# Reversed column order in the shared GEMM helper, and the decode block-selection path widened from 120 to 128 gathered rows

A Trainium2 kernel in Tile, reviewed for correctness before it was run.

## The reference

~~~python
import math
import jax, jax.numpy as jnp
from jax import lax
import numpy as np
D_MODEL = 2048
BATCH = 1
SEQ = 256
DEPTH = 2
DEC_BATCH = 8
DEC_SEQ = 1
PAST_LEN = 2048
PAGE_SIZE = 128
HEAD_DIM = 128
N_A = DEPTH // 2
N_B = DEPTH - N_A
D_A = 3 * D_MODEL // 4
N_HEADS = D_A // HEAD_DIM
N_KV = 4
GROUP = N_HEADS // N_KV
MEM_HEADS = 4
MEM_W = MEM_HEADS * HEAD_DIM
D_MIX = D_A + MEM_W
N_MEM = 256
D_FF = 128 * ((8 * D_MODEL // 3 + 127) // 128)
CONV_W = 3
CMP_STRIDE = 16
CMP_LEN = 2 * CMP_STRIDE
SEL_BLOCK = 64
TOPK = 16
WINDOW = 512
WIN_QBLOCK = 128
SEL_Q_CHUNK = 32
N_BRANCH = 3
N_KV_KINDS = 4
ALPHA = (2 * DEPTH) ** 0.25
BETA = (8 * DEPTH) ** -0.25
LN_EPS = 1e-5
NEG_INF = -1e30
FORCE_SCORE = 1e9
kernel_name = 'yoco_shortconv_nsa_decoder_step'
def layer_norm(x, g, b):
    xf = x.astype(jnp.float32)
    mu = xf.mean(-1, keepdims=True)
    var = jnp.square(xf - mu).mean(-1, keepdims=True)
    return ((xf - mu) * lax.rsqrt(var + LN_EPS)).astype(x.dtype) * g + b
def masked_softmax(s, mask, axis=-1):
    s = jnp.where(mask, s.astype(jnp.float32), NEG_INF)
    return jnp.where(mask, jax.nn.softmax(s, axis=axis), 0.0)
def causal_conv(v, w, prev):
    T = v.shape[1]
    full = jnp.concatenate([prev, v], axis=1)
    out = w[0] * full[:, 0:T]
    for i in range(1, CONV_W):
        out = out + w[i] * full[:, i:i + T]
    return out, full[:, T:]
def mem_attention(qm, mem_k, mem_v):
    B, T = qm.shape[:2]
    q = qm.reshape(B, T, MEM_HEADS, HEAD_DIM) * HEAD_DIM ** -0.5
    s = jnp.einsum('bthd,bmhd->bthm', q, mem_k)
    p = jax.nn.softmax(s.astype(jnp.float32), axis=-1).astype(mem_v.dtype)
    return jnp.einsum('bthm,bmhd->bthd', p, mem_v).reshape(B, T, MEM_W)
def compress_blocks(rows, pos_emb, w):
    B, T = rows.shape[:2]
    nh = T // CMP_STRIDE
    halves = rows[:, :nh * CMP_STRIDE].reshape(B, nh, CMP_STRIDE, N_KV, HEAD_DIM)
    first = jnp.einsum('bnsgd,sde->bnge', halves[:, :-1], w[:CMP_STRIDE])
    second = jnp.einsum('bnsgd,sde->bnge', halves[:, 1:], w[CMP_STRIDE:])
    pos_term = jnp.einsum('ld,lde->e', pos_emb, w)
    return first + second + pos_term
def to_sel_blocks(rows):
    B, T = rows.shape[:2]
    n = -(-T // SEL_BLOCK)
    rows = jnp.pad(rows, ((0, 0), (0, n * SEL_BLOCK - T), (0, 0), (0, 0)))
    return rows.reshape(B, n, SEL_BLOCK, N_KV, HEAD_DIM).transpose(0, 3, 1, 2, 4)
def key_side(k_cmp_rows, v_cmp_rows, k_sel_rows, v_sel_rows, cmp_pos, w_cmp):
    return (compress_blocks(k_cmp_rows, cmp_pos[0], w_cmp[0]),
            compress_blocks(v_cmp_rows, cmp_pos[1], w_cmp[1]),
            to_sel_blocks(k_sel_rows), to_sel_blocks(v_sel_rows))
def prompt_window_bands(k_rows, v_rows):
    T = k_rows.shape[1]
    nb = T // WIN_QBLOCK
    band = jnp.arange(nb)[:, None] * WIN_QBLOCK + jnp.arange(WINDOW + WIN_QBLOCK)[None, :]
    pad = ((0, 0), (WINDOW, 0), (0, 0), (0, 0))
    wk = jnp.pad(k_rows, pad)[:, band]
    wv = jnp.pad(v_rows, pad)[:, band]
    return (wk, wv, band - WINDOW)
def selected_attention(qg, idx, valid, qpos, sel_kb, sel_vb):
    B, T = qg.shape[:2]
    qc = math.gcd(T, SEL_Q_CHUNK)
    nc = T // qc
    def chunks(a):
        return jnp.moveaxis(a.reshape((B, nc, qc) + a.shape[2:]), 1, 0)
    bi = jnp.arange(B)[:, None, None, None]
    gi = jnp.arange(N_KV)[None, None, :, None]
    offs = jnp.arange(SEL_BLOCK)
    def one(args):
        q_c, idx_c, val_c, pos_c = args
        kg = sel_kb[bi, gi, idx_c]
        vg = sel_vb[bi, gi, idx_c]
        s = jnp.einsum('bqgrd,bqgkld->bqgrkl', q_c, kg)
        kpos = idx_c[..., None] * SEL_BLOCK + offs
        mask = val_c[..., None] & (kpos <= pos_c[None, :, None, None, None])
        p = masked_softmax(s, mask[:, :, :, None], axis=(-2, -1)).astype(vg.dtype)
        return jnp.einsum('bqgrkl,bqgkld->bqgrd', p, vg)
    out = lax.map(one, (chunks(qg), chunks(idx), chunks(valid), qpos.reshape(nc, qc)))
    return jnp.moveaxis(out, 0, 1).reshape(qg.shape)
def window_attention(qg, win_k, win_v, win_kpos, qpos):
    B, T = qg.shape[:2]
    nb = win_k.shape[1]
    qb = qg.reshape(B, nb, T // nb, N_KV, GROUP, HEAD_DIM)
    qp = qpos.reshape(nb, T // nb)[:, :, None]
    kp = win_kpos[:, None, :]
    mask = (kp <= qp) & (kp > qp - WINDOW) & (kp >= 0)
    s = jnp.einsum('bnqgrd,bnkgd->bnqgrk', qb, win_k)
    p = masked_softmax(s, mask[None, :, :, None, None, :]).astype(win_v.dtype)
    return jnp.einsum('bnqgrk,bnkgd->bnqgrd', p, win_v).reshape(qg.shape)
def nsa_mixer(q, gate, cmp_k, cmp_v, sel_kb, sel_vb, win_k, win_v, win_kpos, qpos):
    B, T = q.shape[:2]
    qg = q.reshape(B, T, N_KV, GROUP, HEAD_DIM) * HEAD_DIM ** -0.5
    n_cmp = cmp_k.shape[1]
    cmp_start = jnp.arange(n_cmp) * CMP_STRIDE
    cmask = (cmp_start + CMP_LEN - 1)[None, :] <= qpos[:, None]
    s = jnp.einsum('btgrd,bngd->btgrn', qg, cmp_k)
    p_cmp = masked_softmax(s, cmask[None, :, None, None, :])
    o_cmp = jnp.einsum('btgrn,bngd->btgrd', p_cmp.astype(cmp_v.dtype), cmp_v)
    n_slc = sel_kb.shape[2]
    slc_start = jnp.arange(n_slc) * SEL_BLOCK
    overlap = ((cmp_start[:, None] <= slc_start[None, :] + SEL_BLOCK - 1)
               & (cmp_start[:, None] + CMP_LEN - 1 >= slc_start[None, :])).astype(jnp.float32)
    imp = jnp.einsum('btgrn,nj->btgj', p_cmp, overlap)
    blk = jnp.arange(n_slc)[None, :]
    cur = (qpos // SEL_BLOCK)[:, None]
    elig = slc_start[None, :] <= qpos[:, None]
    forced = (blk == 0) | (blk == cur) | (blk == cur - 1)
    score = jnp.where(forced[None, :, None, :], FORCE_SCORE,
                      jnp.where(elig[None, :, None, :], imp, -FORCE_SCORE))
    _, idx = lax.top_k(score, min(TOPK, n_slc))
    valid = jnp.take_along_axis(jnp.broadcast_to(elig[None, :, None, :], score.shape), idx, axis=-1)
    o_sel = selected_attention(qg, idx, valid, qpos, sel_kb, sel_vb)
    o_win = window_attention(qg, win_k, win_v, win_kpos, qpos)
    g = jax.nn.sigmoid(gate.astype(jnp.float32)).astype(q.dtype).reshape(B, T, N_BRANCH, N_KV, GROUP)[..., None]
    o = g[:, :, 0] * o_cmp + g[:, :, 1] * o_sel + g[:, :, 2] * o_win
    return o.reshape(B, T, N_HEADS * HEAD_DIM)
def layer_tail(x, l, y_tok, qm, mem_k, mem_v, ffn_prev, ln_g, ln_b, w_o, w_up, ffn_conv_w, w_down):
    y = jnp.concatenate([y_tok, mem_attention(qm, mem_k, mem_v)], axis=-1) @ w_o[l]
    x = layer_norm(ALPHA * x + y, ln_g[l, 0], ln_b[l, 0])
    up = x @ w_up[l]
    z, new_prev = causal_conv(up[..., :D_FF], ffn_conv_w[l], ffn_prev)
    f = (jax.nn.silu(z) * up[..., D_FF:]) @ w_down[l]
    x = layer_norm(ALPHA * x + f, ln_g[l, 1], ln_b[l, 1])
    return x, new_prev
def a_layers(x, mem_k, mem_v, conv_prev, ffn_prev, ln_g, ln_b, w_in_a, conv_a_w, w_o, w_up, ffn_conv_w, w_down):
    conv_states, ffn_states = [], []
    for l in range(N_A):
        p = x @ w_in_a[l]
        u, b_gate, c_gate, qm = (p[..., :D_A], p[..., D_A:2 * D_A], p[..., 2 * D_A:3 * D_A], p[..., 3 * D_A:])
        c, cs = causal_conv(c_gate * u, conv_a_w[l], conv_prev[l])
        x, fs = layer_tail(x, l, b_gate * c, qm, mem_k[l], mem_v[l], ffn_prev[l],
                           ln_g, ln_b, w_o, w_up, ffn_conv_w, w_down)
        conv_states.append(cs)
        ffn_states.append(fs)
    return x, conv_states, ffn_states
def b_layers(x, qpos, keys, mem_k, mem_v, ffn_prev, ln_g, ln_b, w_in_b, w_o, w_up, ffn_conv_w, w_down):
    hq = N_HEADS * HEAD_DIM
    hg = hq + N_BRANCH * N_HEADS
    ffn_states = []
    for j in range(N_B):
        l = N_A + j
        p = x @ w_in_b[j]
        y_tok = nsa_mixer(p[..., :hq], p[..., hq:hg], *keys, qpos)
        x, fs = layer_tail(x, l, y_tok, p[..., hg:], mem_k[l], mem_v[l], ffn_prev[l],
                           ln_g, ln_b, w_o, w_up, ffn_conv_w, w_down)
        ffn_states.append(fs)
    return x, ffn_states
def setup_inputs(seed: int = 0) -> dict:
    key = jax.random.key(seed)
    ks = jax.random.split(key, 24)
    f32 = jnp.float32
    def nrm(k, shape, scale=1.0):
        return jax.random.normal(k, shape, f32) * scale
    n_pages = PAST_LEN // PAGE_SIZE
    n_pool = (5 * DEC_BATCH * n_pages + 3) // 4
    wb = min(WINDOW, PAST_LEN)
    page_table = jax.random.permutation(ks[7], n_pool)[:DEC_BATCH * n_pages].reshape(DEC_BATCH, n_pages).astype(jnp.int32)
    d_in_a = 3 * D_A + MEM_W
    d_in_b = N_HEADS * HEAD_DIM + N_BRANCH * N_HEADS + MEM_W
    return {
        'x_prompt': nrm(ks[0], (BATCH, SEQ, D_MODEL)),
        'x_sample': nrm(ks[1], (DEC_BATCH, DEC_SEQ, D_MODEL)),
        'cache_kv': nrm(ks[2], (n_pool, PAGE_SIZE, N_KV_KINDS, N_KV, HEAD_DIM)),
        'cache_win': nrm(ks[3], (DEC_BATCH, wb, 2, N_KV, HEAD_DIM)),
        'cache_mem': nrm(ks[4], (DEPTH, DEC_BATCH, N_MEM, 2, MEM_HEADS, HEAD_DIM)),
        'state_conv_mix': nrm(ks[5], (N_A, DEC_BATCH, CONV_W - 1, D_A)),
        'state_conv_ffn': nrm(ks[6], (DEPTH, DEC_BATCH, CONV_W - 1, D_FF)),
        'page_table': page_table,
        'mem_prompt': nrm(ks[8], (BATCH, N_MEM, D_MODEL)),
        'ln_g': 1.0 + nrm(ks[9], (DEPTH, 2, D_MODEL), 0.02),
        'ln_b': nrm(ks[10], (DEPTH, 2, D_MODEL), 0.02),
        'w_in_a': nrm(ks[11], (N_A, D_MODEL, d_in_a), D_MODEL ** -0.5),
        'conv_a_w': nrm(ks[12], (N_A, CONV_W, D_A), CONV_W ** -0.5),
        'w_in_b': nrm(ks[13], (N_B, D_MODEL, d_in_b), D_MODEL ** -0.5),
        'w_o': nrm(ks[14], (DEPTH, D_MIX, D_MODEL), D_MIX ** -0.5 * BETA),
        'w_mem_kv': nrm(ks[15], (DEPTH, D_MODEL, 2 * MEM_W), D_MODEL ** -0.5),
        'w_up': nrm(ks[16], (DEPTH, D_MODEL, 2 * D_FF), D_MODEL ** -0.5),
        'ffn_conv_w': nrm(ks[17], (DEPTH, CONV_W, D_FF), CONV_W ** -0.5),
        'w_down': nrm(ks[18], (DEPTH, D_FF, D_MODEL), D_FF ** -0.5 * BETA),
        'w_kv_shared': nrm(ks[19], (D_MODEL, 6 * N_KV * HEAD_DIM), D_MODEL ** -0.5),
        'cmp_pos': nrm(ks[20], (2, CMP_LEN, HEAD_DIM), 0.1),
        'w_cmp': nrm(ks[21], (2, CMP_LEN, HEAD_DIM, HEAD_DIM), (CMP_LEN * HEAD_DIM) ** -0.5),
    }
def reference(x_prompt, x_sample, cache_kv, cache_win, cache_mem, state_conv_mix, state_conv_ffn, page_table,
              mem_prompt, ln_g, ln_b, w_in_a, conv_a_w, w_in_b, w_o, w_mem_kv, w_up, ffn_conv_w, w_down,
              w_kv_shared, cmp_pos, w_cmp):
    B, T = x_prompt.shape[:2]
    mem_kv = jnp.einsum('bmd,lde->lbme', mem_prompt, w_mem_kv).reshape(DEPTH, B, N_MEM, 2, MEM_HEADS, HEAD_DIM)
    zeros_mix = jnp.zeros((N_A, B, CONV_W - 1, D_A), x_prompt.dtype)
    zeros_ffn = jnp.zeros((DEPTH, B, CONV_W - 1, D_FF), x_prompt.dtype)
    h_p, conv_p, ffn_pa = a_layers(x_prompt, mem_kv[:, :, :, 0], mem_kv[:, :, :, 1], zeros_mix, zeros_ffn,
                                   ln_g, ln_b, w_in_a, conv_a_w, w_o, w_up, ffn_conv_w, w_down)
    kv_p = (h_p @ w_kv_shared).reshape(B, T, 6, N_KV, HEAD_DIM)
    keys_p = key_side(kv_p[:, :, 0], kv_p[:, :, 1], kv_p[:, :, 2], kv_p[:, :, 3], cmp_pos, w_cmp) \
        + prompt_window_bands(kv_p[:, :, 4], kv_p[:, :, 5])
    y_prompt, ffn_pb = b_layers(h_p, jnp.arange(T), keys_p, mem_kv[:, :, :, 0], mem_kv[:, :, :, 1], zeros_ffn,
                                ln_g, ln_b, w_in_b, w_o, w_up, ffn_conv_w, w_down)
    DB, DS = x_sample.shape[:2]
    past_len = page_table.shape[1] * cache_kv.shape[1]
    wb = cache_win.shape[1]
    qpos_s = past_len + jnp.arange(DS)
    h_s, conv_s, ffn_sa = a_layers(x_sample, cache_mem[:, :, :, 0], cache_mem[:, :, :, 1], state_conv_mix,
                                   state_conv_ffn, ln_g, ln_b, w_in_a, conv_a_w, w_o, w_up, ffn_conv_w, w_down)
    kv_s = (h_s @ w_kv_shared).reshape(DB, DS, 6, N_KV, HEAD_DIM)
    rows = [jnp.concatenate([cache_kv[page_table, :, i].reshape(DB, past_len, N_KV, HEAD_DIM), kv_s[:, :, i]], axis=1)
            for i in range(N_KV_KINDS)]
    win = jnp.concatenate([cache_win, kv_s[:, :, 4:]], axis=1)
    win_kpos = (past_len - wb + jnp.arange(wb + DS))[None, :]
    keys_s = key_side(rows[0], rows[1], rows[2], rows[3], cmp_pos, w_cmp) \
        + (win[:, None, :, 0], win[:, None, :, 1], win_kpos)
    y_sample, ffn_sb = b_layers(h_s, qpos_s, keys_s, cache_mem[:, :, :, 0], cache_mem[:, :, :, 1], state_conv_ffn,
                                ln_g, ln_b, w_in_b, w_o, w_up, ffn_conv_w, w_down)
    return (y_prompt, y_sample,
            kv_p[:, :, :N_KV_KINDS], kv_p[:, max(T - WINDOW, 0):, 4:], mem_kv, jnp.stack(conv_p),
            jnp.stack(ffn_pa + ffn_pb),
            kv_s[:, :, :N_KV_KINDS], win[:, -wb:], jnp.stack(conv_s), jnp.stack(ffn_sa + ffn_sb))
_drawn_inputs = setup_inputs
def setup_inputs(seed=0):
    import zlib
    import numpy as np
    out = dict(_drawn_inputs(seed))
    spreads = {}
    factors = {'cmp_pos': 3.139}
    for name, (base, spread) in spreads.items():
        noise = np.random.default_rng([zlib.crc32(name.encode()), seed]).standard_normal(out[name].shape)
        drawn = base * np.exp(spread * noise) if base else spread * noise
        out[name] = __import__('jax').numpy.asarray(drawn.astype(out[name].dtype))
    for name, factor in factors.items():
        out[name] = (out[name] * factor).astype(out[name].dtype)
    return out
~~~

## The kernel before

This version passed the check below.

Parts that the change does not touch are left out, as marked.

~~~python
from collections import deque
from contextlib import ExitStack
import numpy as np
import concourse.bass as bass
import concourse.tile as tile
from concourse import mybir
F32 = mybir.dt.float32
F32R = mybir.dt.float32r
I32 = mybir.dt.int32
BF16 = mybir.dt.bfloat16
AF = mybir.ActivationFunctionType
OP = mybir.AluOpType
AX = mybir.AxisListType
PSUM = bass.MemoryType.PSUM
D, TP, DB, T = 2048, 256, 8, 264
KT = D // 128
DA, NH, NKV, GRP = 1536, 12, 4, 3
DFF, FT = 5504, 43
NMEM, MH = 256, 4
PARTS = [(0, 16), (16, 16), (32, 11)]
ALPHA = 4.0 ** 0.25
EPS = 1e-5
SCALE = 128.0 ** -0.5
NEG = -1e30
# ... lines 25 to 115 left out
CLAY = {}
def make_consts():
    parts = []
    def add(name, a):
        a = np.asarray(a, np.float32).reshape(128, -1)
        CLAY[name] = (sum(x.shape[1] for x in parts), a.shape[1])
# ... lines 122 to 146 left out
    add("slot", np.tile(np.arange(13), (128, 1)))
# ... lines 148 to 161 left out
CONSTS, GATES = make_consts()
class K:
    def __init__(self, ctx, tc, a):
        self.tc, self.nc, self.a = tc, tc.nc, a
        pool = lambda name, **kw: ctx.enter_context(tc.tile_pool(name=name, bufs=1, **kw))
# ... lines 167 to 173 left out
    def phase(self, name):
        return self.tc.tile_pool(name=name, bufs=1, reuse_waits="tile")
    def view(self, t, shape):
        n = int(np.prod(shape[1:]))
        t = t[:, 0:n]
# ... lines 179 to 182 left out
    def big(self, shape, dt=F32, name="big"):
        return self.view(self.p.tile([128, KT * T], dt, name=name, tag="big", bufs=7), shape)
    def acc(self, n=T):
        return self.pp.tile([128, 512], F32, name="acc", tag="acc", bufs=5)[:, 0:n]
    def aux(self, shape=(128, 512)):
        return self.view(self.pp.tile([128, 512], F32, name="aux", tag="aux", bufs=3), shape)
    def row(self, dt=F32, name="row"):
        return self.p.tile([128, T], dt, name=name, tag="row", bufs=6)
    def s2(self, shape, name="s2", dt=F32):
        n = 512 * 4 // (2 if dt == BF16 else 4)
        return self.view(self.p.tile([128, n], dt, name=name, tag="s2", bufs=4), shape)
    def idle(self, tag, shape, name):
        return self.view(self.p.tile([128, 512], F32, name=name, tag=tag, bufs=3), shape)
    def sm(self, shape, name="sm", dt=F32):
        return self.view(self.p.tile([128, 16], dt, name=name, tag="sm", bufs=12), shape)
# ... lines 198 to 226 left out
    def arrive(self, us, gen=1.1):
        free = self.now - 12.0
        if len(self.used) >= self.slots:
            free = max(free, self.used[-self.slots])
        self.bus = max(self.bus, free) + us
# ... lines 232 to 262 left out
    def fetch(self, past=False):
        nc = self.nc
        while len(self.ready) < 3:
            if not self.raw:
                if past and self.blocks and self.blocks[0] is None:
                    self.blocks.popleft()
                if not self.blocks or self.blocks[0] is None:
                    return
                flat, off, n, m = self.blocks.popleft()
                raw = self.view(self.p.tile([128, 1024], F32, name="wr", tag="wr", bufs=3), [128, n, m])
                src = flat[off:off + 128 * n * m].rearrange("(p n m) -> p n m", p=128, n=n)
                for part in ([slice(0, 1), slice(1, 2)] if self.first_load else [slice(0, n)]):
                    self.last_load = nc.sync.dma_start(raw[:, part], src[:, part]).ins
                self.first_load = False
                self.raw += [raw[:, i] for i in range(n)]
                self.bus = max(self.bus, self.now - 4.0) + 0.0029 * n * m / 2
            r = self.raw.pop(0)
            hi = self.p.tile([128, 512], F32R, name="wh", tag="wh", bufs=3)[:, 0:r.shape[1]]
            lo = self.p.tile([128, 512], F32R, name="wl", tag="wl", bufs=3)[:, 0:r.shape[1]]
            self.split(hi, lo, r)
            self.ready.append((hi, lo))
    def take(self):
        self.fetch(past=not self.ready)
        return self.ready.pop(0)
    def mm3(self, out, wh, wl, xh, xl, start, stop):
        mm = self.nc.tensor.matmul
        mm(out, wh, xh, start=start, stop=False)
        mm(out, wh, xl, start=False, stop=False)
        mm(out, wl, xh, start=False, stop=stop)
    def gemm(self, groups, xh, xl, evac, n=T, pre=None, tail=2, wide=False):
        for gi, (xs, ms) in enumerate(groups):
            accs = [self.aux([128, n]) if wide and j == 3 else self.acc(n) for j in range(ms)]
            last = len(xs) - (tail if gi == len(groups) - 1 else 2)
            def mm(j, u, w):
                s = slice(j * 128, j * 128 + 128)
                self.mm3(accs[j], w[0][:, s], w[1][:, s], xh[:, xs[u]], xl[:, xs[u]], u == 0, u == len(xs) - 1)
            for u in range(last):
                if pre:
                    pre(gi, u)
                w = self.take()
                for j in range(ms):
                    mm(j, u, w)
                if self.later and u >= 3:
                    v, scale, c = self.later.pop(0)
                    self.nc.vector.scalar_tensor_tensor(v, v, scale, c, op0=OP.mult, op1=OP.subtract)
                yield 0.33 * ms
            us = range(last, len(xs))
            if pre:
                for u in us:
                    pre(gi, u)
            if len(us) == 1:
                w = self.take()
                for j in range(ms):
                    mm(j, last, w)
                self.fetch()
                for j in range(ms):
                    evac(gi, j, accs[j])
            else:
                self.fetch()
                ws = [self.ready.pop(0) for _ in us]
                for j in range(ms):
                    if j < ms - 2:
                        for u, w in zip(us, ws):
                            mm(j, u, w)
                    else:
                        if j == max(ms - 2, 0):
                            for u, w in zip(us[:-1], ws):
                                for i in range(j, ms):
                                    mm(i, u, w)
                        mm(j, us[-1], ws[-1])
                    evac(gi, j, accs[j])
            yield 0.33 * ms * len(us)
    def split(self, hi, lo, src):
        self.nc.scalar.copy(hi, src)
        self.nc.vector.tensor_sub(lo, src, hi)
    def setup(self):
        nc, p, a = self.nc, self.p, self.a
        self.ident = p.tile([128, 128], F32, name="ident")
        nc.gpsimd.dma_start(self.ident, a["ident"])
        self.eps = p.tile([128, 1], F32, name="eps")
        nc.vector.memset(self.eps, EPS)
        self.o_all = p.tile([128, 128], F32, name="o_all")
        nc.vector.memset(self.o_all, 1.0 / D)
        self.ln = p.tile([128, 2, 2, 2, KT], F32, name="ln")
        nc.gpsimd.dma_start(self.ln, a["ln"])
        self.cwa = p.tile([128, 3, 12], F32, name="cwa")
        nc.gpsimd.dma_start(self.cwa, a["cw_a"])
    def load_split(self, src, n, whole=False):
        nc = self.nc
        h = self.big([128, KT, n], F32R, name="xh")
        l = self.big([128, KT, n], F32R, name="xl")
        full = self.big([128, KT, n], name="xraw") if whole else None
        def load(s, c, queue=nc.sync):
            queue.dma_start(full[:, s:s + c], src[:, s:s + c])
        def part(s, c=2):
            if whole:
                raw = full[:, s:s + c]
            else:
                raw = self.s2([128, c, n], "xraw")
                nc.sync.dma_start(raw, src[:, s:s + c])
            self.split(h[:, s:s + c], l[:, s:s + c], raw)
        return h, l, load, part
    def mem_k(self, l, mk, mh, ml, pre=None):
        nc = self.nc
        def evac(g, m, ps):
            nc.scalar.copy(mk[:, m], ps)
        yield from self.gemm([(range(KT), 4)], mh, ml, evac, n=NMEM, pre=pre)
        nc.sync.dma_start(self.a["o_mk"][l], mk)
    def mem_v(self, l, mv, mh, ml, pre=None):
        nc = self.nc
        accs = [self.acc(512) for _ in range(2)]
        for k in range(KT):
            if pre:
                pre(0, k)
            wh, wl = self.take()
            for j in range(2):
                s = slice(j * 128, j * 128 + 128)
                mm = nc.tensor.matmul
                mm(accs[j], mh[:, k, s], wh, start=k == 0, stop=False)
                mm(accs[j], ml[:, k, s], wh, start=False, stop=False)
                mm(accs[j], mh[:, k, s], wl, start=False, stop=k == KT - 1)
            yield 1.3
        self.fetch()
        for j in range(2):
            nc.vector.tensor_copy(mv[:, j], accs[j])
        nc.sync.dma_start(self.a["o_mv"][l], mv)
    def mem_load(self, l, kv, b4):
        t = self.big([128, 4, 1024], name="mkvt")
        def load():
            for j in range(4):
                with self.tc.issue_after(self.last_load):
                    self.nc.sync.dma_start(t[:, j], self.a["mkv"][l, kv, b4][:, j])
                yield 0.0, 2.0
        return t, load()
    def mem_att(self, l, qm, mk, mv, yh, yl, keys=(), prompt=lambda: True):
        nc, a = self.nc, self.a
        qd = self.row(name="qmd")[:, 0:256].rearrange("p (b h i) -> p b h i", b=DB, h=MH)
        nc.vector.memset(qd, 0.0)
        for b in range(DB):
            nc.vector.tensor_copy(qd[:, b, :, b], qm[:, :, TP + b])
        def put(s, cols, src):
            if yl is None:
                nc.scalar.copy(yh[:, s, cols], src)
            else:
                self.split(yh[:, s, cols], yl[:, s, cols], src)
        ps = self.aux([128, 256])
        for b4 in range(2):
            if keys:
                kt = keys[b4]
            else:
                kt, load = self.mem_load(l, 0, b4)
# ... lines 414 to 592 left out
    def w_out(self, l, yh, yl, x, side=None, pre=None):
        s = self.ln_begin()
        def before(g, u):
# ... lines 596 to 598 left out
            if pre:
                pre(g, u)
        def evac(g, j, ps):
            self.ln_add(s, 4 * g + j, ps, ALPHA)
        ks = [12, 13, 14, 15] + list(range(12))
# ... lines 604 to 608 left out
    def ffn_body(self, l, s0, side):
        nc, a, p = self.nc, self.a, self.q2
        cw = p.tile([128, 3, FT], F32, name="cwf")
        nc.sync.dma_start(cw, a["cw_f"][l])
        st = p.tile([128, FT, 2, DB], F32, name="stf")
        nc.sync.dma_start(st, a["st_f"][l])
        nc.sync.dma_start(a["o_cf1"][l], st[:, :, 1])
        dec = p.tile([128, FT, DB], F32, name="dec")
        tmp = self.s2([128, FT, DB], "dtmp")
        bc = lambda i: cw[:, i, :, None].to_broadcast([128, FT, DB])
        cs = p.tile([128, FT, 10], F32, name="csf")
# ... lines 620 to 639 left out
        def up(part):
# ... lines 641 to 644 left out
            pairs = [[j for j in (j0 + i, j0 + i + 1) if j < j0 + n] for i in range(0, n, 2)]
            def evac(g, m, ps):
                js = pairs[g]
                if m < len(js):
# ... lines 649 to 659 left out
        def down(part):
            gh, gl = gs.pop(part)
            def evac(g, j, ps):
                m = 4 * g + j
                if part == 0:
# ... lines 665 to 696 left out
    def mixer_a(self, xh, xl, mk, mv):
        nc, a, p = self.nc, self.a, self.q2
        qm = p.tile([128, MH, T], F32, name="qm", bufs=1)
        yh = self.big([128, KT, T], F32R, name="yh")
        yl = self.big([128, KT, T], F32R, name="yl")
        st = p.tile([128, 12, 2, DB], F32, name="sta")
        nc.gpsimd.dma_start(st, a["st_a"])
        nc.gpsimd.dma_start(a["o_cm1"], st[:, :, 1])
        dec = p.tile([128, 12, DB], F32, name="deca")
        tmp = p.tile([128, 12, DB], F32, name="tmpa")
# ... lines 707 to 710 left out
        cs = p.tile([128, 12, 10], F32, name="csa")
        hold = {}
        cw = self.cwa
        def q_evac(g, m, ps):
            nc.scalar.activation(qm[:, m], ps, AF.Copy, scale=SCALE)
        def evac(g, m, ps):
            i, kind = divmod(4 * g + m, 3)
            if kind == 0:
# ... lines 719 to 741 left out
    def page_index(self):
# ... lines 743 to 745 left out
        self.ik = p.tile([128, 128], I32, name="ik")
# ... lines 747 to 749 left out
        self.iv = p.tile([128, 2, DB], I32, name="iv")
# ... lines 751 to 756 left out
        self.val = p.tile([128, 2, 32], F32, name="val")
        nc.vector.scalar_tensor_tensor(self.val, pj, 8.0, self.cst("jg")[:, None, :].to_broadcast([128, 2, 32]),
                                       op0=OP.mult, op1=OP.add)
        self.mask = p.tile([128, 2, 128], BF16, name="mask")
# ... lines 761 to 764 left out
        self.tri = p.tile([128, 30, 30], BF16, name="tri")
# ... lines 766 to 768 left out
    def idx(self, shape, name):
        return self.p.tile([128, 512], I32, name=name, tag="s2", bufs=4)[:, 0:shape[1]]
# ... lines 771 to 793 left out
    def decode_queries(self):
        nc, a, p = self.nc, self.a, self.q
        qT = self.qT
        qd = self.q2.tile([128, 96], F32, name="qd")
        nc.vector.tensor_copy(qd.rearrange("p (b h) -> p h b", h=NH), qT[:, 0:NH, TP:T])
        qw = self.q2.tile([128, 3080], F32, name="qw")
# ... lines 800 to 802 left out
        for l0 in range(0, 32, 8):
            w = self.view(self.p.tile([128, 1024], F32, name="wkt", tag="wr", bufs=3), [128, 8, 128])
# ... lines 805 to 813 left out
        qz = p.tile([128, DB, NKV, 32], F32, name="qz")
# ... lines 815 to 819 left out
    def gates(self):
# ... lines 821 to 829 left out
        self.gd = p.tile([128, 3, 2], F32, name="gd")
# ... lines 831 to 833 left out
        self.gn = p.tile([128, DB], F32, name="gn")
# ... lines 835 to 838 left out
        self.gq = p.tile([128, 2, 36], F32, name="gq")
# ... lines 840 to 842 left out
    def kv_begin(self):
        p = self.q
        self.kvn = p.tile([128, 512], F32, name="kvn")
        self.vnew = self.dram.tile([DB, 512], F32, name="vnew")
        self.kwd = p.tile([128, 4, DB], F32, name="kwd")
        self.ksd = p.tile([128, 4, DB], F32, name="ksd")
        self.kc = p.tile([128, 128], F32, name="kc")
        self.vcz = p.tile([128, 4, 128], F32, name="vcz")
        self.kvst = p.tile([128, 4, T], F32, name="kvst")
        self.pos = p.tile([128, 3, 128], F32, name="pos")
    def kv_group(self, i, xh, xl):
        nc, a = self.nc, self.a
        st = self.kvst
# ... lines 856 to 860 left out
        def pre(g, u):
            if i < 2 and u == 12:
                box["w"] = self.big([128, 32, 128], name="wnat")
                nc.gpsimd.dma_start(box["w"], a["wV" if i else "wK"])
        def evac(g, m, ps):
            nc.scalar.copy(st[:, m], ps)
            if i in (2, 3):
# ... lines 868 to 918 left out
    def cmp_k(self, b, S):
        nc, a = self.nc, self.a
        ps = self.aux([128, 128])
        for ph in range(2):
            kt = self.big([128, 8, 4, 16, 8], name="kct")
            for j in range(8):
                c = b * 16 + ph * 8 + j
                nc.gpsimd.indirect_dma_start(
                    out=kt[:, j].rearrange("p g s n -> p (g s n)"), out_offset=None, in_=a["kcmp"],
                    in_offset=bass.IndirectOffsetOnAxis(ap=self.ik[:, c:c + 1], axis=0))
            yield self.arrive(7.5, 8.3)
            for s in range(16):
                for g in range(4):
                    c = s * 192 + (b * 4 + g) * 6
                    nc.tensor.matmul(ps[32 * g:32 * g + 8, ph * 64:ph * 64 + 64].rearrange("p (j n) -> p j n", n=8),
                                     self.qw[:, c:c + 8], kt[:, :, g, s], start=s == 0, stop=s == 15)
            yield 2.9
            self.consumed()
        for g in range(4):
            q = slice(32 * g, 32 * g + 8)
            (nc.vector.tensor_copy if g % 2 else nc.scalar.copy)(S[q, b % 4, 1:129], ps[q])
    def new_S(self):
        S = self.q.tile([128, 4, 130], F32, name="S", bufs=2)
        self.nc.vector.memset(S, 0.0)
        return S
    def cmp_softmax(self, hf, S):
# ... lines 945 to 948 left out
        for j in range(4):
            m = slice(24 - 8 * j, 152 - 8 * j)
            qz = self.qz[:, 4 * hf + j].rearrange("p g c -> p (g c)")
            nc.tensor.matmul(ps[:, j], qz, self.pos[:, 1], start=True, stop=False)
            nc.tensor.matmul(ps[:, j], self.cst("a0")[:, m], S[:, j, 1:129], start=False, stop=False)
            nc.tensor.matmul(ps[:, j], self.cst("ap")[:, m], S[:, j, 2:130], start=False, stop=False)
            nc.tensor.matmul(ps[:, j], self.cst("am")[:, m], S[:, j, 0:128], start=False, stop=True)
        t = self.s2([128, 4, 128], "pc")
        nc.vector.tensor_add(t, ps, self.cst("dm")[:, None, :].to_broadcast([128, 4, 128]))
        st = self.sm([128, 3, 4], "st")
        nc.vector.reduce_max(st[:, 0], t, axis=AX.X)
        nc.vector.tensor_sub(t, t, st[:, 0, :, None].to_broadcast([128, 4, 128]))
        nc.scalar.activation(t, t, AF.Exp)
        nc.vector.reduce_sum(st[:, 1], t, axis=AX.X)
        nc.vector.reciprocal(st[:, 2], st[:, 1])
        nc.vector.tensor_mul(st[:, 2], st[:, 2], self.cst("rmask"))
        nc.vector.tensor_mul(t, t, st[:, 2, :, None].to_broadcast([128, 4, 128]))
        im = self.row(name="im")[:, 0:120].rearrange("p (b j) -> p b j", b=4)
        nc.vector.reduce_sum(im, t[:, :, 4:124].rearrange("p b (j k) -> p b j k", k=4), axis=AX.X)
        nc.vector.tensor_add(im, im, t[:, :, 3:123:4])
        yield 5.1, 6.0
        pt = self.aux([128, 4, 128])
        for j in range(4):
            nc.tensor.transpose(pt[:, j], t[:, j], self.ident)
        pT = self.q.tile([128, 4, 128], F32, name="pTc", bufs=2)
        nc.scalar.copy(pT, pt)
        self.pT[hf] = pT
        yield 0.45, 1.0
        ip = self.aux([128, 30])
        for j in range(4):
            nc.tensor.matmul(ip[32 * j:32 * j + 32], self.cst("gsel")[:, 32 * j:32 * j + 32], im[:, j], start=True, stop=True)
        s = self.q.tile([128, 30], F32, name="imps")
        nc.vector.tensor_copy(s, ip)
        sh = [128, 30, 30]
        gt = self.s2([128, 30, 30], "rgt", BF16)
        eq = self.s2([128, 30, 30], "req", BF16)
        si, sj = s[:, None, :].to_broadcast(sh), s[:, :, None].to_broadcast(sh)
        nc.vector.tensor_tensor(gt, si, sj, op=OP.is_gt)
        nc.vector.tensor_tensor(eq, si, sj, op=OP.is_equal)
        nc.vector.tensor_mul(eq, eq, self.tri)
        nc.vector.tensor_add(gt, gt, eq)
        rank = self.q.tile([128, 30], F32, name="rank")
        nc.vector.reduce_sum(rank, gt, axis=AX.X)
        sh = [128, 13, 30]
        oh = self.s2(sh, "oh")
        nc.vector.tensor_tensor(oh, rank[:, None, :].to_broadcast(sh), self.cst("slot")[:, :, None].to_broadcast(sh),
                                op=OP.is_equal)
        nc.vector.tensor_mul(oh, oh, self.val[:, hf, None, 1:31].to_broadcast(sh))
        sl = self.sm([128, 15], "sl")
        nc.vector.reduce_sum(sl[:, 0:13], oh, axis=AX.X)
        nc.vector.tensor_copy(sl[:, 13:15], self.val[:, hf, 0:32:31])
        sh = [128, 4, 15, 2]
        se = self.row(name="se")[:, 0:120]
        nc.vector.tensor_tensor(se.rearrange("p (g a i) -> p g a i", g=4, i=2),
                                sl[:, None, :, None].to_broadcast(sh), self.cst("rm")[:, :, None, None].to_broadcast(sh),
                                op=OP.mult)
        yield 0.4, 9.0
        px = self.aux([128, 4])
        nc.tensor.matmul(px[0:120], se, self.cst("gm"), start=True, stop=True)
        ix = self.q.tile([128, 4], I32, name="ix", bufs=2)
        nc.vector.tensor_scalar(ix[0:120], px[0:120], 2.0, self.cst("p2")[0:120], op0=OP.mult, op1=OP.add)
        self.ix[hf] = ix
        yield 0.1
    def cmp_v(self, hf, zT):
        nc, a = self.nc, self.a
        pT = self.pT[hf]
        for sh in range(2):
            pss = [self.aux([128, 4, 128]) for _ in range(2)]
            for j in range(4):
                b = 4 * hf + j
                vt = self.big([128, 8, 4, 128], name="vct")
                nc.gpsimd.indirect_dma_start(
                    out=vt.rearrange("p s g d -> p (s g d)"), out_offset=None, in_=a["vcmp"],
                    in_offset=bass.IndirectOffsetOnAxis(ap=self.iv[:, sh, b:b + 1], axis=0))
                yield self.arrive(7.0)
                for s4 in range(2):
                    for g in range(4):
                        nc.tensor.matmul(pss[s4][32 * g:32 * g + 32], pT[:, j, 32 * g:32 * g + 32],
                                         vt[:, 4 * s4:4 * s4 + 4, g], start=j == 0, stop=j == 3)
                yield 1.9
                self.consumed()
            zs = []
            for s4 in range(2):
                z = self.s2([128, 4, 128], "z")
                nc.scalar.activation(z, pss[s4], AF.Copy, scale=self.gd[:, 0, hf:hf + 1])
                zs.append(z)
            yield 0.0, 1.0
            for s4 in range(2):
                pz = self.aux([128, 4, 128])
                for s in range(4):
                    nc.tensor.transpose(pz[:, s], zs[s4][:, s], self.ident)
                pv = pz.rearrange("p s (c x) -> p s c x", x=8)
                s0 = sh * 8 + s4 * 4
                for h in range(2):
                    nc.vector.tensor_copy(
# ... lines 1044 to 1046 left out
    def cmp_out(self, zT):
# ... lines 1048 to 1054 left out
        self.oc = self.q.tile([128, 96], F32, name="oc")
        nc.scalar.copy(self.oc, ps)
    def win_k(self, hf):
        nc, a = self.nc, self.a
        ps = self.aux()
        for j2 in range(2):
# ... lines 1061 to 1063 left out
            for i in range(2):
# ... lines 1065 to 1067 left out
                for g in range(4):
                    nc.tensor.matmul(ps[32 * g:32 * g + 32], self.qz[:, b, g], t[:, i, g], start=j == 0, stop=j == 3)
            yield 1.9
            self.consumed()
        st = self.sm([128, 4], "st")
        nc.vector.reduce_max(st[:, 0:1], ps, axis=AX.X)
        nc.vector.tensor_scalar_mul(st[:, 0:1], st[:, 0:1], -1.0)
        pr = self.s2([128, 512], "pr")
        nc.scalar.activation(pr, ps, AF.Exp, bias=st[:, 0:1], accum_out=st[:, 1:2])
        nc.vector.reciprocal(st[:, 2:3], st[:, 1:2])
        nc.vector.tensor_scalar(pr, pr, st[:, 2:3], self.gd[:, 2, hf:hf + 1], op0=OP.mult, op1=OP.mult)
        self.wp[hf] = pr
    def win_v(self, hf):
        nc, a = self.nc, self.a
        vts = []
        for j2 in range(2):
            t = self.big([128, 2, 4, 4, 128], name="winv")
            nc.gpsimd.dma_start(t.rearrange("p b c g d -> p (b c g d)"), a["win"][2 * hf + j2, 1])
            for i in range(2):
                b = 4 * hf + 2 * j2 + i
                nc.sync.dma_start(t[127:128, i, 3], self.kvn[32 + b:33 + b].rearrange("p (g d) -> p g d", g=4))
            vts.append((t, self.arrive(7.0)))
        yield 0.0, 4.0
        pt = self.aux([128, 4, 128])
        for c in range(4):
            nc.tensor.transpose(pt[:, c], self.wp[hf][:, c * 128:c * 128 + 128], self.ident)
        pT = self.s2([128, 4, 128], "pT")
        nc.scalar.copy(pT, pt)
        yield 0.45, 1.0
        o = self.aux([128, 4, 128])
        for j2 in range(2):
            t, wait = vts[j2]
            yield wait
            for i in range(2):
                j = 2 * j2 + i
                for c in range(4):
                    for g in range(4):
                        f = 32 * g + 8 * j
                        nc.tensor.matmul(o[32 * g:32 * g + 8, j], pT[:, c, f:f + 8], t[:, i, c, g], start=c == 0, stop=c == 3)
            yield 2.2
            self.consumed()
        self.add_o(hf, o)
    def gather(self, hf, src, j):
        nc, a = self.nc, self.a
        t = self.big([128, 32, 128], name="sel")
        nc.gpsimd.indirect_dma_start(
            out=t[0:120].rearrange("p e d -> p (e d)"), out_offset=None, in_=a[src],
            in_offset=bass.IndirectOffsetOnAxis(ap=self.ix[hf][0:120, j:j + 1], axis=0))
        return t
    def sel_k(self, hf, pr):
        nc = self.nc
        pss = [(self.acc(512) if hf else self.aux())[:, 0:w] for w in (480, 481)]
        for j in range(4):
            b = 4 * hf + j
            kt = self.gather(hf, "ksel", j)
            yield self.arrive(5.0)
            done = []
            def score(q, kT):
                c = 120 * (q % 4)
                for g in range(4):
                    out = pss[q // 4][32 * g:32 * g + 32, c:c + 120].rearrange("p (e x) -> p e x", x=30)
                    nc.tensor.matmul(out, self.qz[:, b, g], kT[:, :, g], start=j == 0 and q % 4 == 0,
                                     stop=j == 3 and q == 3)
                if q == 7:
                    for g in range(4):
                        nc.tensor.matmul(pss[1][32 * g:32 * g + 32, 480:481], self.qz[:, b, g], self.ksd[:, g, b:b + 1],
                                         start=False, stop=j == 3)
            for q in range(8):
                ps = self.view(self.aux() if q % 2 else self.acc(512), [128, 4, 120])
                for e in range(4):
                    nc.tensor.transpose(ps[:, e], kt[0:120, 4 * q + e], self.ident[0:120, 0:120])
                kT = self.s2([128, 4, 4, 30], "ksT")
                (nc.scalar.copy if q % 2 else nc.vector.tensor_copy)(kT.rearrange("p e g x -> p e (g x)"), ps)
                if len(done) == 2:
                    score(*done.pop(0))
                done.append((q, kT))
                yield 0.7
            self.consumed()
            for d in done:
                score(*d)
            yield 0.5
        st = self.sm([128, 8], "st")
        for i in range(2):
            nc.vector.reduce_max(st[:, i:i + 1], pss[i], axis=AX.X)
        nc.vector.tensor_tensor(st[:, 2:3], st[:, 0:1], st[:, 1:2], op=OP.max)
        nc.vector.tensor_scalar_mul(st[:, 2:3], st[:, 2:3], -1.0)
        for i, w in enumerate((480, 481)):
            nc.scalar.activation(pr[:, 480 * i:480 * i + w], pss[i], AF.Exp, bias=st[:, 2:3],
                                 accum_out=st[:, 3 + i:4 + i])
        nc.vector.tensor_add(st[:, 5:6], st[:, 3:4], st[:, 4:5])
        nc.vector.reciprocal(st[:, 6:7], st[:, 5:6])
        gs = self.sm([128, 4], "gs")
        nc.vector.tensor_scalar(gs, self.cst("gm"), st[:, 6:7], self.gd[:, 1, hf:hf + 1], op0=OP.mult, op1=OP.mult)
        self.spawn(self.sel_p(hf, pr, gs))
    def sel_p(self, hf, pr, gs):
        nc = self.nc
        pT = self.big([128, 32, 128], name="pT")
        yield 0.0, 2.0
        for q in range(8):
            t = self.s2([128, 484], "pe")
            def spread(c, e0, n):
                sh = [128, n, 4, 30]
                nc.vector.tensor_tensor(t[:, c:c + 120 * n].rearrange("p (e g x) -> p e g x", g=4, x=30),
                                        pr[:, 30 * e0:30 * (e0 + n)].rearrange("p (e x) -> p e x", x=30)[:, :, None, :]
                                        .to_broadcast(sh), gs[:, None, :, None].to_broadcast(sh), op=OP.mult)
            if q == 0:
                spread(0, 0, 1)
                nc.vector.tensor_mul(t[:, 120:124], gs, pr[:, 960:961].to_broadcast([128, 4]))
                spread(124, 1, 3)
            else:
                spread(0, 4 * q, 4)
            ps = self.aux([128, 4, 128])
            for e in range(4):
                n = 124 if q == e == 0 else 120
                c = 120 * e + (4 if q == 0 and e else 0)
                nc.tensor.transpose(ps[0:n, e], t[:, c:c + n], self.ident)
            d = pT[:, 4 * q:4 * q + 4].rearrange("p e (j g r) -> p e g j r", j=4, g=4)
            ps = ps.rearrange("p e (g j r) -> p e g j r", j=4, g=4)
            if q == 0:
                nc.scalar.copy(d[0:124, 0], ps[0:124, 0])
                nc.scalar.copy(d[0:120, 1:4], ps[0:120, 1:4])
            else:
                nc.scalar.copy(d[0:120], ps[0:120])
            yield 0.45, 0.3
        self.sT[hf] = pT
    def sel_v(self, hf):
        nc = self.nc
        vts = []
        def load(j):
            t = self.gather(hf, "vsel", j)
            nc.sync.dma_start(t[120:124, 0], self.vnew[4 * hf + j].rearrange("(g d) -> g d", g=4))
            vts.append((t, self.arrive(5.0)))
        for j in range(3):
            load(j)
        yield lambda: hf in self.sT
        pT = self.sT[hf]
        yield 0.0, 0.8
        o = self.aux([128, 4, 128])
        for j in range(4):
            if j >= 3:
                load(j)
            vt, wait = vts[j]
            yield wait
            for e in range(32):
                n, c = 124 if e == 0 else 120, 32 * (e % 4)
                nc.tensor.matmul(o[c:c + 32, j], pT[0:n, e, 32 * j:32 * j + 32], vt[0:n, e], start=e < 4, stop=e >= 28)
            yield 2.0
            self.consumed()
        nc.scalar.copy(self.on3[:, 4 * hf:4 * hf + 4], o)
    def add_o(self, hf, o):
        nc = self.nc
        for g in range(4):
            q = slice(32 * g, 32 * g + 8)
            d = self.on2[q, 4 * hf:4 * hf + 4]
            nc.vector.tensor_add(d, d, o[q])
    def dec_out(self, hf, y):
        nc = self.nc
        ot = self.aux([128, 4, 12])
        for j in range(4):
            nc.tensor.matmul(ot[:, j], self.on2[:, 4 * hf + j], self.cst("c1"), start=True, stop=False)
            nc.tensor.matmul(ot[:, j], self.on3[:, 4 * hf + j], self.cst("c2"), start=False, stop=True)
        dst = y[:, 0:12, TP + 4 * hf:TP + 4 * hf + 4].rearrange("p (g r) b -> p b g r", g=4)
        oc = self.oc.rearrange("p (h g b r) -> p h g b r", h=2, g=4, b=4)
        for j in range(4):
            nc.vector.tensor_add(dst[:, j], ot[:, j].rearrange("p (g r) -> p g r", g=4), oc[:, hf, :, j])
    def cmp_prompt(self):
        nc = self.nc
        cm = self.cst("cmask").rearrange("p (q n) -> p q n", q=2)
        sTs, ts = [], []
        self.pcs = []
        def scores(r):
            ps = self.acc(256)
            for g in range(4):
                nc.tensor.matmul(ps[32 * g:32 * g + 32], self.kc[:, 32 * g:32 * g + 32], self.qT[:, 3 * g + r, 0:256],
                                 start=True, stop=True)
            sT = self.idle("wl", [128, 256], "scT")
            nc.scalar.copy(sT, ps)
            sTs.append(sT)
        def soft(r):
            ps = self.view(self.acc(512), [128, 2, 4, 32])
            for qt in range(2):
                nc.tensor.transpose(ps[:, qt].rearrange("p g n -> p (g n)"), sTs[r][:, qt * 128:qt * 128 + 128], self.ident)
            t = self.row(name="pcp")[:, 0:256].rearrange("p (q g n) -> p q g n", q=2, g=4)
            st = self.q.tile([128, 3, 8], F32, name="stc", bufs=2)
            for qt in range(2):
                nc.vector.tensor_add(t[:, qt], ps[:, qt], cm[:, qt, None, :].to_broadcast([128, 4, 32]))
            tv = t.rearrange("p q g n -> p (q g) n")
            bc = lambda i: st[:, i, :, None].to_broadcast([128, 8, 32])
            nc.vector.reduce_max(st[:, 0], tv, axis=AX.X)
            nc.vector.tensor_sub(tv, tv, bc(0))
            nc.scalar.activation(tv, tv, AF.Exp)
            nc.vector.reduce_sum(st[:, 1], tv, axis=AX.X)
            nc.vector.reciprocal(st[:, 2], st[:, 1])
            for qt in range(2):
                d = st[:, 2, 4 * qt:4 * qt + 4]
                nc.vector.scalar_tensor_tensor(d, d, self.cst("cvalid")[:, qt:qt + 1], self.gq[:, qt, r:12:3],
                                               op0=OP.mult, op1=OP.mult)
            nc.vector.tensor_mul(tv, tv, bc(2))
            ts.append(t)
        def back(r):
            pt = self.view(self.acc(256), [128, 2, 128])
            for qt in range(2):
                nc.tensor.transpose(pt[:, qt], ts[r][:, qt].rearrange("p g n -> p (g n)"), self.ident)
            pT = self.q2.tile([128, 256], F32, name="pcT", bufs=3)
            nc.scalar.copy(pT, pt.rearrange("p q n -> p (q n)"))
            self.pcs.append(pT)
        for r in range(3):
            scores(r)
# ... lines 1276 to 1282 left out
    def heads(self, y):
        nc = self.nc
        s = {}
        def scores(h):
            g = h // 3
            t2 = self.acc(512)
            out = []
            for qt in (1, 0):
                n = 128 * (qt + 1)
                ps = self.view(self.acc(512) if qt else t2[:, 0:256], [128, 2, n])
                nc.tensor.matmul(ps, self.qT[:, h, qt * 128:qt * 128 + 128], self.kall[:, g, :, 0:n], start=True, stop=False)
                for i in range(2):
# ... lines 1295 to 1343 left out
    def layer_b(self, xh, xl, mk, mv, m1, keys, pre):
# ... lines 1345 to 1364 left out
        def dec():
            yield from queries()
            yield from self.decode_queries()
            for b in range(DB):
                if b % 4 == 0:
                    S = self.new_S()
# ... lines 1371 to 1377 left out
            zT = self.q2.tile([128, 16, 2, 96], F32, name="zT")
            self.on2 = self.q2.tile([128, DB, 128], F32, name="on2")
# ... lines 1380 to 1428 left out
    def run(self):
# ... lines 1430 to 1435 left out
        x1 = self.dram.tile([128, KT, T], F32, name="x1")
        with self.phase("a") as self.q2:
            mk = self.q2.tile([128, MH, NMEM], F32, name="mk")
            mv = self.q2.tile([128, 2, 512], F32, name="mv")
# ... lines 1440 to 1486 left out
        m1 = tc.tile_pool(name="m1", bufs=1, reuse_waits="tile", side="right")
        m1p = m1.__enter__()
        mk = m1p.tile([128, MH, NMEM], F32, name="mk")
        mv = m1p.tile([128, 2, 512], F32, name="mv")
# ... lines 1491 to 1494 left out
        with self.phase("b") as self.q:
            ct = self.q.tile([128, CONSTS.shape[1]], F32, name="consts")
# ... lines 1497 to 1512 left out
OUTS = dict(o_mk=(2, 128, MH, NMEM), o_mv=(2, 128, 2, 512), o_y=(128, KT, T), o_cf=(2, 128, FT, 10),
# ... lines 1514 to 1534 left out
def kernel(**inputs):
# ... lines 1536 to 1540 left out
    for n, v in arrays.items():
        a[n] = nc.dram_tensor(n, v.shape, mybir.dt.from_np(v.dtype), kind="ExternalInput").ap()
    for n, shape in OUTS.items():
        a[n] = nc.dram_tensor(n, shape, F32, kind="ExternalOutput").ap()
# ... lines 1545 to 1549 left out
~~~

## The change

The GEMM helper streams the moving operand with its columns in reverse and hands each evacuation a reversed view of the accumulator, so callers still see columns in order. In the selected-attention decode path, each KV group is padded from 30 to 32 rows, so index build, gather, transposes and value matmuls all run on full 128-partition tiles. The new token's probability and value row move into the first spare row of each group, and the remaining spare positions carry zero probability. This removes the 120/124-row special cases for the first chunk.

~~~diff
--- before.py
+++ after.py
@@ -294,9 +294,10 @@
             accs = [self.aux([128, n]) if wide and j == 3 else self.acc(n) for j in range(ms)]
             last = len(xs) - (tail if gi == len(groups) - 1 else 2)
             def mm(j, u, w):
                 s = slice(j * 128, j * 128 + 128)
-                self.mm3(accs[j], w[0][:, s], w[1][:, s], xh[:, xs[u]], xl[:, xs[u]], u == 0, u == len(xs) - 1)
+                self.mm3(accs[j], w[0][:, s], w[1][:, s], xh[:, xs[u]][:, ::-1], xl[:, xs[u]][:, ::-1], u == 0,
+                         u == len(xs) - 1)
             for u in range(last):
                 if pre:
                     pre(gi, u)
                 w = self.take()
@@ -315,9 +316,9 @@
                 for j in range(ms):
                     mm(j, last, w)
                 self.fetch()
                 for j in range(ms):
-                    evac(gi, j, accs[j])
+                    evac(gi, j, accs[j][:, ::-1])
             else:
                 self.fetch()
                 ws = [self.ready.pop(0) for _ in us]
                 for j in range(ms):
@@ -329,9 +330,9 @@
                             for u, w in zip(us[:-1], ws):
                                 for i in range(j, ms):
                                     mm(i, u, w)
                         mm(j, us[-1], ws[-1])
-                    evac(gi, j, accs[j])
+                    evac(gi, j, accs[j][:, ::-1])
             yield 0.33 * ms * len(us)
     def split(self, hi, lo, src):
         self.nc.scalar.copy(hi, src)
         self.nc.vector.tensor_sub(lo, src, hi)
@@ -993,21 +994,22 @@
         oh = self.s2(sh, "oh")
         nc.vector.tensor_tensor(oh, rank[:, None, :].to_broadcast(sh), self.cst("slot")[:, :, None].to_broadcast(sh),
                                 op=OP.is_equal)
         nc.vector.tensor_mul(oh, oh, self.val[:, hf, None, 1:31].to_broadcast(sh))
-        sl = self.sm([128, 15], "sl")
+        sl = self.sm([128, 16], "sl")
         nc.vector.reduce_sum(sl[:, 0:13], oh, axis=AX.X)
         nc.vector.tensor_copy(sl[:, 13:15], self.val[:, hf, 0:32:31])
-        sh = [128, 4, 15, 2]
-        se = self.row(name="se")[:, 0:120]
+        nc.vector.tensor_copy(sl[:, 15:16], self.val[:, hf, 0:1])
+        sh = [128, 4, 16, 2]
+        se = self.row(name="se")[:, 0:128]
         nc.vector.tensor_tensor(se.rearrange("p (g a i) -> p g a i", g=4, i=2),
                                 sl[:, None, :, None].to_broadcast(sh), self.cst("rm")[:, :, None, None].to_broadcast(sh),
                                 op=OP.mult)
         yield 0.4, 9.0
         px = self.aux([128, 4])
-        nc.tensor.matmul(px[0:120], se, self.cst("gm"), start=True, stop=True)
+        nc.tensor.matmul(px, se, self.cst("gm"), start=True, stop=True)
         ix = self.q.tile([128, 4], I32, name="ix", bufs=2)
-        nc.vector.tensor_scalar(ix[0:120], px[0:120], 2.0, self.cst("p2")[0:120], op0=OP.mult, op1=OP.add)
+        nc.vector.tensor_scalar(ix, px, 2.0, self.cst("p2"), op0=OP.mult, op1=OP.add)
         self.ix[hf] = ix
         yield 0.1
     def cmp_v(self, hf, zT):
         nc, a = self.nc, self.a
@@ -1110,10 +1112,10 @@
     def gather(self, hf, src, j):
         nc, a = self.nc, self.a
         t = self.big([128, 32, 128], name="sel")
         nc.gpsimd.indirect_dma_start(
-            out=t[0:120].rearrange("p e d -> p (e d)"), out_offset=None, in_=a[src],
-            in_offset=bass.IndirectOffsetOnAxis(ap=self.ix[hf][0:120, j:j + 1], axis=0))
+            out=t.rearrange("p e d -> p (e d)"), out_offset=None, in_=a[src],
+            in_offset=bass.IndirectOffsetOnAxis(ap=self.ix[hf][:, j:j + 1], axis=0))
         return t
     def sel_k(self, hf, pr):
         nc = self.nc
         pss = [(self.acc(512) if hf else self.aux())[:, 0:w] for w in (480, 481)]
@@ -1125,19 +1127,19 @@
             def score(q, kT):
                 c = 120 * (q % 4)
                 for g in range(4):
                     out = pss[q // 4][32 * g:32 * g + 32, c:c + 120].rearrange("p (e x) -> p e x", x=30)
-                    nc.tensor.matmul(out, self.qz[:, b, g], kT[:, :, g], start=j == 0 and q % 4 == 0,
+                    nc.tensor.matmul(out, self.qz[:, b, g], kT[:, :, g, 0:30], start=j == 0 and q % 4 == 0,
                                      stop=j == 3 and q == 3)
                 if q == 7:
                     for g in range(4):
                         nc.tensor.matmul(pss[1][32 * g:32 * g + 32, 480:481], self.qz[:, b, g], self.ksd[:, g, b:b + 1],
                                          start=False, stop=j == 3)
             for q in range(8):
-                ps = self.view(self.aux() if q % 2 else self.acc(512), [128, 4, 120])
+                ps = self.view(self.aux() if q % 2 else self.acc(512), [128, 4, 128])
                 for e in range(4):
-                    nc.tensor.transpose(ps[:, e], kt[0:120, 4 * q + e], self.ident[0:120, 0:120])
-                kT = self.s2([128, 4, 4, 30], "ksT")
+                    nc.tensor.transpose(ps[:, e], kt[:, 4 * q + e], self.ident)
+                kT = self.s2([128, 4, 4, 32], "ksT")
                 (nc.scalar.copy if q % 2 else nc.vector.tensor_copy)(kT.rearrange("p e g x -> p e (g x)"), ps)
                 if len(done) == 2:
                     score(*done.pop(0))
                 done.append((q, kT))
@@ -1162,41 +1164,29 @@
     def sel_p(self, hf, pr, gs):
         nc = self.nc
         pT = self.big([128, 32, 128], name="pT")
         yield 0.0, 2.0
+        sh = [128, 4, 4, 30]
         for q in range(8):
-            t = self.s2([128, 484], "pe")
-            def spread(c, e0, n):
-                sh = [128, n, 4, 30]
-                nc.vector.tensor_tensor(t[:, c:c + 120 * n].rearrange("p (e g x) -> p e g x", g=4, x=30),
-                                        pr[:, 30 * e0:30 * (e0 + n)].rearrange("p (e x) -> p e x", x=30)[:, :, None, :]
-                                        .to_broadcast(sh), gs[:, None, :, None].to_broadcast(sh), op=OP.mult)
+            t = self.s2([128, 4, 4, 32], "pe")
+            nc.vector.memset(t[:, :, :, 30:32], 0.0)
+            nc.vector.tensor_tensor(t[:, :, :, 0:30], pr[:, 120 * q:120 * q + 120].rearrange("p (e x) -> p e x", x=30)
+                                    [:, :, None, :].to_broadcast(sh), gs[:, None, :, None].to_broadcast(sh), op=OP.mult)
             if q == 0:
-                spread(0, 0, 1)
-                nc.vector.tensor_mul(t[:, 120:124], gs, pr[:, 960:961].to_broadcast([128, 4]))
-                spread(124, 1, 3)
-            else:
-                spread(0, 4 * q, 4)
+                nc.vector.tensor_mul(t[:, 0, :, 30], gs, pr[:, 960:961].to_broadcast([128, 4]))
             ps = self.aux([128, 4, 128])
             for e in range(4):
-                n = 124 if q == e == 0 else 120
-                c = 120 * e + (4 if q == 0 and e else 0)
-                nc.tensor.transpose(ps[0:n, e], t[:, c:c + n], self.ident)
-            d = pT[:, 4 * q:4 * q + 4].rearrange("p e (j g r) -> p e g j r", j=4, g=4)
-            ps = ps.rearrange("p e (g j r) -> p e g j r", j=4, g=4)
-            if q == 0:
-                nc.scalar.copy(d[0:124, 0], ps[0:124, 0])
-                nc.scalar.copy(d[0:120, 1:4], ps[0:120, 1:4])
-            else:
-                nc.scalar.copy(d[0:120], ps[0:120])
+                nc.tensor.transpose(ps[:, e], t[:, e].rearrange("p g x -> p (g x)"), self.ident)
+            nc.scalar.copy(pT[:, 4 * q:4 * q + 4].rearrange("p e (j g r) -> p e g j r", j=4, g=4),
+                           ps.rearrange("p e (g j r) -> p e g j r", j=4, g=4))
             yield 0.45, 0.3
         self.sT[hf] = pT
     def sel_v(self, hf):
         nc = self.nc
         vts = []
         def load(j):
             t = self.gather(hf, "vsel", j)
-            nc.sync.dma_start(t[120:124, 0], self.vnew[4 * hf + j].rearrange("(g d) -> g d", g=4))
+            nc.sync.dma_start(t[30:128:32, 0], self.vnew[4 * hf + j].rearrange("(g d) -> g d", g=4))
             vts.append((t, self.arrive(5.0)))
         for j in range(3):
             load(j)
         yield lambda: hf in self.sT
@@ -1208,10 +1198,10 @@
                 load(j)
             vt, wait = vts[j]
             yield wait
             for e in range(32):
-                n, c = 124 if e == 0 else 120, 32 * (e % 4)
-                nc.tensor.matmul(o[c:c + 32, j], pT[0:n, e, 32 * j:32 * j + 32], vt[0:n, e], start=e < 4, stop=e >= 28)
+                c = 32 * (e % 4)
+                nc.tensor.matmul(o[c:c + 32, j], pT[:, e, 32 * j:32 * j + 32], vt[:, e], start=e < 4, stop=e >= 28)
             yield 2.0
             self.consumed()
         nc.scalar.copy(self.on3[:, 4 * hf:4 * hf + 4], o)
     def add_o(self, hf, o):
~~~

## The check

The check is the build for the chip, then a run in the instruction-level simulator with its race detector on. The run must end, and the outputs must be finite and agree with the reference within bounds. The ways it can end:

A. it passes
B. a data race: two accesses to the same memory (SBUF, PSUM or DRAM) that nothing orders, a PSUM bank conflict among them
C. a semaphore race: a wait that different increments can meet, or an increment or clear that is not ordered with a wait and can change what the wait sees
D. deadlock or hang: instructions wait on each other for ever, whether the build finds the cycle, the simulator stops, or the run times out
E. NaN or inf turns up in an output or on the way
F. wrong values: finite, but they differ from the reference by more than the check allows
G. a read of memory that was never written or still holds another tile's data, or an access out of bounds
H. the build refuses the kernel: no space, an operand or instruction that the hardware rules do not allow, or a check of the builder such as low-precision accumulation
I. the chip stops the program with an error

## The review, before the run

**GEMM reversal.** Every product in `gemm` goes through the inner `mm`, which now reverses both `xh[:, xs[u]]` and `xl[:, xs[u]]`. All three products of `mm3` therefore land in the same reversed PSUM column, and the K-sum of each column is unchanged.

Both evacuation sites pass `accs[j][:, ::-1]`, the single-tail branch and the general one. With n = 264 or 256, column c is stored at n-1-c and read back at c. A later slice such as the decode columns 256..263 composes with the reversed view. `mem_v` issues its own matmuls and is untouched, so it stays in natural order on both sides.

The remaining question is whether a step of -1 is accepted by slicing, by a float32r moving operand and by dependency tracking. VectorE's fast-mode conditions name unit step ±1, and the ISA step is a signed field. No line shown proves the matmul side. A tracker that computed the extent of a negative step wrongly would miss an ordering.

**Index build.** `sl` has 16 columns, and all are written: 0:13, 13:15 and the new 15:16. Column 15 repeats block 0, so the padded index is valid. `se` is 4·16·2 = 128 columns, inside the 264-wide row tile.

Row p is now 32g+2a+i instead of 30g+2a+i. `ix` is `2*px + p2`, and `p2` is unchanged, so it must depend only on i. `val` is 8·page + `jg`, and eight units per page fit two blocks times four groups, so g is already in `val`. `p2` is then p mod 2, which both layouts share. Its definition is not shown. Constants are reshaped to 128 rows, so the full read is in range.

**Keys.** The gather writes all 128 partitions, and the transposes read all 128. `kT` is 4·4·32 = 512 floats, exactly the `s2` slot. `kT[:, :, g, 0:30]` drops the padded rows, so score columns 120q+30e+x and column 960 keep their meaning. The repeated block never enters the softmax.

**Probabilities.** `memset(t[:, :, :, 30:32], 0.0)` and the multiply into `0:30` together cover all 512 elements. For q = 0 the new-token value overwrites `t[:, 0, :, 30]`, on the same engine and tile, so the order is tracked. The multiply still has three free dimensions. The copy into `pT` has the shape that q > 0 used before.

**Values.** `t[30:128:32, 0]` names partitions 30, 62, 94 and 126, four rows for four groups. They match probability row 32g+30 at e = 0. Row 30 at e > 0 and row 31 at every e are zero probability against finite gathered data. No unwritten byte meets the zero weights.

The `vnew` DMA now overlaps the gather, whereas before it wrote the disjoint rows 120:124. This is a write-after-write on one tile across Pool and SP. Tile orders it by the gather's completion, with the gather first in code. The matmuls read `vt` and depend on both writes.

The SP queue may stall longer. It already had to respect the slot release of the same tile, so no new cycle appears. The partition step of 32 is on dim 0 of a DMA. The one-row partition-step rule in the Trainium skill's SBUF page is stated for compute engines.

**Slots and banks.** No tile is added. The `big`, `s2`, `sm`, `acc` and `aux` counts and the first-write order stay as they were. `px`, the key transposes and the `sel_p` transposes each stay within one 2 KiB bank. The start/stop flags of `pss` and `o` are unchanged. The value matmuls still use four 32-row output tiles.

**Numerics.** Per-column GEMM sums are the same. Selection adds only zero terms. Indices are small integers and exact in fp32.

**Least trust.** The place that deserves the least trust is the negative-step operand in `mm`: builder rules for float32r, and overlap tracking. Next are the stepped-partition DMA and the unseen `p2`.

Chances: A 72%, B 4%, C 1%, D 2%, E 1%, F 7%, G 2%, H 10%, I 1%.

Forecast: A

## The result

The version passed the check. It also gave the right result on a Trainium2 chip.

## Which parts matter

Each of these was run through the same check:

- the change without its part at lines 997 to 1009 (from `sl = self.sm([128, 15], "sl")`) of the kernel before: read memory that it had not written, or went out of bounds ("RuntimeError: Attempt to read data for sbuf tensor ix_18708 (id: 2575) accessed memory that's partially uninitialized")
- the change without its part at lines 1114 to 1129 (from `out=t[0:120].rearrange("p e d -> p (e d)"), out_offset=None, in_=a[src`) of the kernel before: was refused by the build ("AssertionError: matmul output free dimension mismatch: expected 128 (rhs free dimension), but got 120 /   line 210, in weave: v = next(s["g"]) /   line 1388, in dec: yield from self.sel_k(hf, zf[:, 1024 * hf:1024 * hf + 961])")
- the change without its part at lines 1198 to 1213 (from `nc.sync.dma_start(t[120:124, 0], self.vnew[4 * hf + j].rearrange("(g d`) of the kernel before: passed the check

## Why

The version holds because each of its two layout changes is carried through on both the writing and the reading side.

**Reversal.** All three products of `mm3` take `xh[:, xs[u]][:, ::-1]` or its `xl` twin. Column c of each product therefore accumulates at n-1-c, over every trip of u. Both evacuation sites read through `accs[j][:, ::-1]`, which puts c back. The sum over K for each column is unchanged. Reversing one operand of the pair, or leaving unreversed an evacuation branch that is taken, would add or deliver mismatched columns (not run). The full run shows that builder, simulator and race detector accept a step of -1 on float32r operands and PSUM views.

**Index rows.** The gather now reads `self.ix[hf][:, j:j + 1]` on 128 partitions, so all 128 must be written. The sixteenth column of `sl`, the 128-wide `se` and the unsliced `tensor_scalar` into `ix` do that. With that part left out, the run stopped on `ix_18708` as "partially uninitialized". Column 15 repeats block 0, so the padding rows fetch real, finite data. Row p is 32g+2a+i, so its parity is still i, which suits `2*px + p2` if `p2` is a parity. Its definition is left out.

**Keys.** A transposed chunk is 4·32 = 128 columns, while a score chunk is 4·30 = 120. The slice `kT[:, :, g, 0:30]` joins the two and keeps the repeated block out of the softmax. With the gather and score part left out, the build refused the matmul: "expected 128 (rhs free dimension), but got 120".

**Probabilities.** `nc.vector.memset(t[:, :, :, 30:32], 0.0)` and the multiply into `0:30` cover the whole tile. For q = 0 the new token's probability then goes to `t[:, 0, :, 30]`. The memset and the new token's write overlap at column 30 of the same tile, so Tile keeps those two in order. Without the memset, the transposes would read unwritten or stale columns (not run).

**Values.** `t[30:128:32, 0]` is partitions 30, 62, 94 and 126, the rows of the new-token probabilities at e = 0. This DMA now overwrites rows that the gather also writes. The Trainium skill's page on DMA says that only a completion semaphore orders two DMAs. Tile must supply that wait, as `gather` comes first in code on the same tile. The race detector found nothing.

**What is not settled.** With the `sel_v` part left out, the version still passed. By reading, that mixture computes something else:
- `vnew` lands on rows 120..123, which are group 3's x = 24..27 at e = 0 and carry real block probabilities.
- The matmuls drop rows 124..127 at e = 0 and 120..127 at every other e, so group 3 loses blocks a = 12, 13 and 14 there, and a = 14 and its new-token row at e = 0.
- Rows 30, 62 and 94 at e = 0 multiply the new token's probability by a gathered row of block 0.

So the bounds do not notice an error of that size in the selected branch. A softmax spread over 961 keys, then gated and projected, makes a small effect plausible, but no run measures it. The pass therefore shows that the new `sel_v` is legal and race-free. That its rows are the right ones rests on the count above. The same caution applies to `p2`, and no run isolates the reversal.

## On a chip

The version also gave the right result on a Trainium2 chip, so the reversed operands and the four-row stepped DMA at least run there. The Trainium skill's page on DMA says that the partition comes from dim 0 alone, which is where `t[30:128:32, 0]` steps. Since the simulator check passed with `sel_v` in its old form, and the chip's tolerance is not shown, a right result may not prove that those four rows land exactly.

## The review in hindsight

The forecast of A was right. The pairing of the two `[:, ::-1]` sites holds by reading, though no run isolates it. The count of partitions 30, 62, 94 and 126 against probability row 32g+30 is right by reading, but the run without the `sel_v` part shows that it did not decide the check. The statement that all sixteen columns of `sl` are written is the producer side of what the first left-out run stopped on; the review did not spell out that the gather now reads all 128 rows of `ix`. The remark on `kT[:, :, g, 0:30]` matches the second.

One real gap: the review used row placement in `sel_v` as an argument for passing the check and never asked how large a value error the check would notice. The run without that part shows that at least that misplacement did not fail. Correctness and passing were two questions in that place. The review was also right to give the stepped partition DMA and the unseen `p2` little trust. Neither is pinned down by value in any run shown.

## What to carry to other kernels

When a tile is padded to full partitions, follow the new row number through every stage: index build, gather, transpose, score slice, probability rows and value rows. Here the three parts that were run in their old form gave an unwritten read, a shape refusal and, in the value stage, no complaint at all. Check that padding rows hold written, finite data and carry zero weight. A pass against the reference does not prove a small contribution's layout, so count those rows by hand.
